# A change to a kernel

A Trainium2 kernel in raw Bass. Each change is traced through the code before it is run; then its result is given, and at the end why.

## The inputs

From the reference program:

~~~python
D_MODEL = 1024
BATCH = 1
SEQ = 512
DEPTH = 1
GRID_W = 64
CTX_LEN = 256
SSD_HEADS = 8
SSD_HEAD_DIM = 64
SSD_INNER = SSD_HEADS * SSD_HEAD_DIM
SSD_STATE = 64
SSD_GROUPS = 2
SSD_CONV = 5
SSD_XBC = SSD_INNER + 2 * SSD_GROUPS * SSD_STATE
SSD_COLS = SSD_INNER + SSD_XBC + 2 * SSD_HEADS
HG_HEADS = 4
HG_DK = 128
HG_DV = 128
HG_INNER = HG_HEADS * HG_DV
HG_COLS = 5 * HG_INNER
D_MIX = SSD_INNER + HG_INNER
IN_COLS = SSD_COLS + HG_COLS
CHUNK = 64
N_EXPERTS = 32
TOP_K = 4
D_FF = D_MODEL
SWIGLU_ALPHA = 1.702
SWIGLU_LIMIT = 7.0
MOE_BLOCK = 128
EPS = 1e-6
kernel_name = 'hybrid_ssd_hgrn2_moe_diffusion_block'
_drawn_inputs = setup_inputs
def setup_inputs(seed: int = 0) -> dict:
    key = jax.random.key(seed)
    ks = jax.random.split(key, 26)
    f32 = jnp.float32
    nrm = lambda k, shape, s: jax.random.normal(k, shape, f32) * s
    dt0 = jnp.exp(jax.random.uniform(ks[10], (DEPTH, 2, SSD_HEADS), f32, math.log(1e-3), math.log(1e-1)))
    return {
        'x': nrm(ks[0], (BATCH, SEQ, D_MODEL), 1.0),
        'c': nrm(ks[1], (BATCH, D_MODEL), 1.0),
        'ctx': nrm(ks[2], (BATCH, CTX_LEN, D_MODEL), 1.0),
        'c_ctx': nrm(ks[3], (D_MODEL,), 1.0),
        'ada_w': nrm(ks[4], (DEPTH, D_MODEL, 6 * D_MODEL), 0.5 * D_MODEL ** -0.5),
        'ada_b': nrm(ks[5], (DEPTH, 6 * D_MODEL), 0.02),
        'mix_pre_norm': 1.0 + nrm(ks[6], (DEPTH, D_MODEL), 0.02),
        'mix_post_norm': 1.0 + nrm(ks[7], (DEPTH, D_MODEL), 0.02),
        'w_in': nrm(ks[8], (DEPTH, D_MODEL, IN_COLS), D_MODEL ** -0.5),
        'w_out': nrm(ks[9], (DEPTH, D_MIX, D_MODEL), D_MIX ** -0.5),
        'ssd_conv_w': nrm(ks[11], (DEPTH, SSD_CONV, SSD_XBC), SSD_CONV ** -0.5),
        'ssd_conv_b': nrm(ks[12], (DEPTH, SSD_XBC), 0.02),
        'ssd_dt_bias': dt0 + jnp.log(-jnp.expm1(-dt0)),
        'ssd_a_log': jnp.log(jax.random.uniform(ks[13], (DEPTH, 2, SSD_HEADS), f32, 1.0, 16.0)),
        'ssd_d': 1.0 + nrm(ks[14], (DEPTH, SSD_HEADS), 0.1),
        'ssd_norm': 1.0 + nrm(ks[15], (DEPTH, SSD_INNER), 0.02),
        'hg_lb': 1.0 + nrm(ks[16], (DEPTH + 1, 2, HG_INNER), 0.1),
        'hg_norm': 1.0 + nrm(ks[17], (DEPTH, HG_INNER), 0.02),
        'ffn_pre_norm': 1.0 + nrm(ks[18], (DEPTH, D_MODEL), 0.02),
        'ffn_post_norm': 1.0 + nrm(ks[19], (DEPTH, D_MODEL), 0.02),
        'router_w': nrm(ks[20], (DEPTH, D_MODEL, N_EXPERTS), D_MODEL ** -0.5),
        'router_b': nrm(ks[21], (DEPTH, N_EXPERTS), 0.01),
        'moe_w1': nrm(ks[22], (DEPTH, N_EXPERTS, D_MODEL, 2 * D_FF), D_MODEL ** -0.5),
        'moe_b1': nrm(ks[23], (DEPTH, N_EXPERTS, 2 * D_FF), 0.02),
        'moe_w2': nrm(ks[24], (DEPTH, N_EXPERTS, D_FF, D_MODEL), D_FF ** -0.5),
        'moe_b2': nrm(ks[25], (DEPTH, N_EXPERTS, D_MODEL), 0.02),
    }
def setup_inputs(seed=0):
    import zlib
    import numpy as np
    out = dict(_drawn_inputs(seed))
    spreads = {}
    factors = {'ctx': 5.511,
     'c_ctx': 6.275,
     'mix_pre_norm': 2.938,
     'mix_post_norm': 3.113,
     'ssd_conv_b': 3.393,
     'ssd_norm': 4.904,
     'hg_lb': 8.0,
     'hg_norm': 5.884,
     'ffn_post_norm': 25.707,
     'router_b': 4.283,
     'moe_b1': 8.0,
     'moe_b2': 8.0,
     'ssd_d': 2.751}
    for name, (base, spread) in spreads.items():
        noise = np.random.default_rng([zlib.crc32(name.encode()), seed]).standard_normal(out[name].shape)
        drawn = base * np.exp(spread * noise) if base else spread * noise
        out[name] = __import__('jax').numpy.asarray(drawn.astype(out[name].dtype))
    for name, factor in factors.items():
        out[name] = (out[name] * factor).astype(out[name].dtype)
    return out
~~~

## The kernel

This version passes the check below. Parts that the changes do not touch are left out, as marked.

~~~python
from contextlib import ExitStack
import numpy as np
import concourse.bass as bass
from concourse import mybir
F32 = mybir.dt.float32
BF16 = mybir.dt.bfloat16
F16 = mybir.dt.float16
U32 = mybir.dt.uint32
ALU = mybir.AluOpType
ACT = mybir.ActivationFunctionType
AX = mybir.AxisListType.X
P = 128
D = 1024
# ... lines 14 to 17 left out
NL, NCX = SEQ // P, CTX // P
# ... lines 19 to 25 left out
NE, TOPK, DFF = 32, 4, 1024
# ... lines 27 to 29 left out
PAIRS = NE // 2
HEAVY, MID, LIGHT, SMALL = P, 3 * P // 4, P // 2, P // 4
N_HEAVY, N_SMALL = 6, 4
MOST = PAIRS + 21
NIT = MOST + 1
NCOL = 2 * NIT
# ... lines 36 to 58 left out
BACK1 = [("dt", 0), ("bl", 0), ("ds", 0), ("ada", 6), ("bc", 0), ("cl", 0), ("ada", 7)]
# ... lines 60 to 70 left out
def group(u):
    n = {"xl": "xs", "xc": "xs", "bl": "bcd", "bc": "bcd", "cl": "bcd", "dt": "bcd", "ds": "bcd"}.get(u[0], u[0])
# ... lines 73 to 79 left out
for _n, _w in (("c", 16), ("mpre", 8), ("fpre", 8), ("cw", 30), ("cb", 6), ("adb", 48)):
    CC[_n] = slice(_o, _o + _w)
# ... lines 82 to 104 left out
for _n, _w in (("krow", NE), ("kcol", 1), ("ecol", 1), ("trow", NCOL), ("mrow", NCOL), ("crow", NCOL), ("kfac", NCOL),
               ("steps", NL), ("edges", 3), ("heavy", 6 * NL), ("light", 6 * NL), ("small", 6 * NL), ("offh", 2), ("offl", 2), ("offs", 2)):
    RC[_n] = slice(_o, _o + _w)
    _o += _w
NRC = _o
def route_consts():
# ... lines 111 to 115 left out
    t[:NE, RC["ecol"]] = np.arange(NE)[:, None]
    n = np.arange(NCOL)
    i, odd = n // 2, n % 2
    base, over = i < PAIRS, (i >= PAIRS) & (odd == 0)
    t[:, RC["trow"]] = np.where(base, np.where(odd, np.where(i < N_SMALL, NE - N_SMALL + i, PAIRS - N_SMALL + i), i), -5)
    t[:, RC["mrow"]] = np.where(over, i - PAIRS, -5)
    t[:, RC["crow"]] = np.where(base, -1, np.where(over, -(1 + SMALL + MID * (i - PAIRS)), -1000))
    t[:, RC["kfac"]] = np.where(odd, np.where(i < N_SMALL, 4, 2), np.where(i < N_HEAVY, 1, 2))
    t[:, RC["steps"]] = SMALL + MID * np.arange(NL)[None, :]
    t[:, RC["edges"]] = [N_HEAVY, PAIRS, NE - N_SMALL]
# ... lines 126 to 134 left out
def program(nc, x, ctx_in, cols, rows, w_ada, w_in, w_out, w_rt, w1, w2, bb, cf_in, cu_in, rc_in, out):
    with ExitStack() as es:
        sems = {}
        def sem(n):
            if n not in sems:
                sems[n] = es.enter_context(nc.semaphore(n))
            return sems[n]
# ... lines 142 to 171 left out
        def at(o, n, pat=None, **kw):
            v = arena[:, o:o + n]
            return v.rearrange(pat, **kw) if pat else v
# ... lines 175 to 234 left out
        bpt = at(M0 + 5632, 1536).bitcast(BF16)
        BIASH, BIASL = slice(0, 3), slice(32, 35)
# ... lines 237 to 243 left out
        def rtake(n):
            rpos[0] += n
            assert rpos[0] <= M0 + 5632
            return rpos[0] - n
        identb, leb, onesb = [at(rtake(P // 2), P // 2).bitcast(BF16) for _ in range(3)]
        M3b, KMb = [at(rtake(NL * NE // 2), NL * NE // 2).bitcast(BF16).rearrange("p (c e) -> p c e", c=NL) for _ in range(2)]
        rc = at(rtake(NRC), NRC)
        rcv = {n: rc[:, s] for n, s in RC.items()}
# ... lines 252 to 259 stand in the diff
        nego, ecolh = [ecols[:, 12 + j:13 + j].bitcast(F16)[:, 0:1] for j in range(2)]
        rank0 = at(rtake(NL), NL)
        cuf = cu[:].rearrange("p m t -> p (m t)")
        Rk = cuf[:, 0:NL * NCOL].bitcast(F32).rearrange("p (c n) -> p c n", c=NL)
        KS = cuf[:, NL * NCOL:NL * NCOL + NL * NCOL // 2].bitcast(BF16).rearrange("p (c n) -> p c n", c=NL)
# ... lines 265 to 280 left out
        cnt_u = sb("cnt_u", [1, 2], U32)
        eid = sb("eid", [1, NCOL], U32)
# ... lines 283 to 287 left out
        ps = [pall[:, b, :] for b in range(8)]
# ... lines 289 to 293 left out
        bp_d = nc.dram_tensor("bp_d", (3, NE, 3 * D), BF16, kind="Internal").ap()
# ... lines 295 to 302 left out
            def done(ins, s):
                ins.then_inc(sem(s), 1)
                n[s] = n.get(s, 0) + 1
                eng.wait_ge(sem(s), n[s])
# ... lines 307 to 313 left out
        def pair(i, base=0):
            return lambda a, b: a * i + (a * base + b)
        SMALLS = [i < N_SMALL for i in range(N_HEAVY)] + [False]
        block = es.enter_context(nc.Block())
        @block.sync
        def _(sp):
# ... lines 320 to 324 left out
            def load(i):
                name, j = LOADS[i]
                for p in BEFORE[name, j] if i >= 4 else ():
                    sp.wait_ge(sem("unit_done"), LAST[p] + 1)
# ... lines 329 to 341 left out
                if LOADS[i - 2] in (("ada", 7), ("ada", 11)):
                    b = LOADS[i - 2][1] // 4 - 1
                    sp.wait_ge(sem("unit_read"), NU[LOADS[i - 2]] + 1)
# ... lines 345 to 353 left out
            sp.wait_ge(sem("x_turned"), 2 * NT)
# ... lines 355 to 358 left out
            sp.wait_ge(sem("unit_done"), 4)
            nc.sync.dma_start(bsrc[0:NE, :], bb).then_inc(sem("bias_src"), 16)
            sp.wait_ge(sem("bias_split"), 5)
            for r in range(3):
                nc.sync.dma_start(bp_d[r], bparts[0:NE, r, :]).then_inc(sem("bias_stored"), 16)
            for i in range(AT["v", 0], AT["z", 0] + 1):
                load(i)
            sp.wait_ge(sem("unit_done"), NU[BACK_G[-1]] + 1)
            sp.wait_ge(sem("conv_done"), len(CONVS))
            sp.wait_ge(sem("ada_out"), 16 * len(TAIL))
# ... lines 369 to 378 left out
            sp.wait_ge(sem("mix_turned"), NL)
# ... lines 380 to 383 left out
                return w1[e, r % 4] if r < 8 else w2[e, r - 8]
            def load_room(r, e):
                nc.sync.dma_start(room[r], weights(r, e).rearrange("a p (k n) -> p (a k) n", k=4)).then_inc(sem(f"room_in{r}"), 16)
# ... lines 387 to 404 stand in the diff
                sp.wait_ge(sem("xn_ready"), c + 1)
                nc.sync.dma_start(xn_d[c * P:(c + 1) * P, :], x1n[c]).then_inc(sem("rows_out"), 16)
                if c == 2:
                    sp.wait_ge(sem("unit_done"), len(UNITS))
                    for r in (1, 2):
                        load_room(r, FIRST_E)
                    load_half(3, 0, FIRST_E)
                    load_room(8, FIRST_E)
                    load_half(9, 0, FIRST_E)
            sp.wait_ge(sem("rows_out"), 32 * NL)
# ... lines 415 to 423 stand in the diff
                sp.wait_ge(sem("heavy_up"), n(8, 2 * r + 2))
                load_room(r, e)
            def load_down(e, n, o):
                for r in (8, 9):
                    sp.wait_ge(sem("down"), n(8, o + 2 * (r - 8) + 2))
                    load_room(r, e)
            def load_pair(n):
                el0, eh, el = [expert(n(2, j)) for j in (1, 2, 3)]
                for r in range(3):
# ... lines 433 to 450 stand in the diff
            load_down(expert(n(2, 1)), n, 0)
            sp.wait_ge(sem("heavy_up"), n(8, 8))
            nc.sync.dma_start(fx, x1_d.rearrange("(c p) n -> p c n", p=P)).then_inc(sem("res_in"), 16)
            nc.sync.dma_start(gw2, g_d.to_broadcast([P, D])).then_inc(sem("res_in"), 16)
            sp.wait_ge(sem("all_scattered"), 1)
# ... lines 456 to 458 left out
            for c in range(NL):
                sp.wait_ge(sem("out_ready"), c + 1)
                nc.sync.dma_start(out[c * P:(c + 1) * P, :], fo[:, c]).then_inc(sem("out_done"), 16)
            sp.wait_ge(sem("out_done"), 16 * NL)
        @block.tensor
        def _(pe):
            mm = nc.tensor.matmul
            tp = nc.tensor.transpose
            def unit(u):
# ... lines 468 to 492 left out
                if name == "dt":
                    for k in range(KD):
                        g = slice(32 * (k // 2), 32 * (k // 2) + 32)
# ... lines 496 to 499 left out
                if name == "ds":
# ... lines 501 to 552 left out
            def sums(c):
# ... lines 554 to 556 left out
                for d in range(2):
                    for h in range(HH):
                        sl = slice(h * HD, (h + 1) * HD)
# ... lines 560 to 562 left out
            for c in range(NL):
# ... lines 564 to 570 left out
                for L in range(8):
# ... lines 572 to 586 left out
                    if L == 3:
                        pe.wait_ge(sem("unit_read"), NU["v", c] + 1)
                        pe.wait_ge(sem("hkw"), HSUM[c + 1])
                        for d in HDIRS[c]:
                            for h in range(HH):
                                sl = slice(h * HD, (h + 1) * HD)
# ... lines 593 to 599 left out
                for h in range(HH):
                    sl = slice(h * HD, (h + 1) * HD)
# ... lines 602 to 607 left out
            for d in range(2):
# ... lines 609 to 618 left out
                for h in range(HH):
                    sl = slice(h * HD, (h + 1) * HD)
# ... lines 621 to 626 left out
            pe.wait_ge(sem("unit_read"), NU["ds", 0] + 1)
            for c in range(NL):
                if c >= 2:
                    pe.wait_ge(sem("o_sum"), c)
                for h in range(HH):
                    sl = slice(h * HD, (h + 1) * HD)
# ... lines 633 to 640 left out
            for d in range(2):
                sl = slice(8 * d, 8 * d + 8)
# ... lines 643 to 673 left out
            for n, (d, t) in enumerate(STEPS):
# ... lines 675 to 679 left out
                for g in range(SG):
                    o = ps[6 + d][64 * g:64 * g + 64, 0:256]
                    sl, sv = slice(64 * g, 64 * g + 64), slice(256 * g, 256 * g + 256)
# ... lines 683 to 695 left out
            def decays(m):
                c, g = m // 2, m % 2
                sl, gs = slice(c * P, (c + 1) * P), slice(64 * g, 64 * g + 64)
# ... lines 699 to 711 left out
            def scores(m):
                c, g = m // 2, m % 2
                sl, gs = slice(c * P, (c + 1) * P), slice(64 * g, 64 * g + 64)
# ... lines 715 to 721 left out
                for h in range(4 * g, 4 * g + 4):
                    hs = slice(h * 64, (h + 1) * 64)
# ... lines 724 to 782 left out
            last.then_inc(sem("route_step"), 1)
            for c in range(NL):
                last = mm(ps[1][0:NE, c * P:(c + 1) * P], M3b[:, c, :], identb, start=True, stop=True)
            last.then_inc(sem("route_step"), 1)
# ... lines 787 to 789 left out
            last.then_inc(sem("route_step"), 1)
            for c in range(NL):
                last = mm(ps[4][0:NE, c * P:(c + 1) * P], KMb[:, c, :], identb, start=True, stop=True)
            last.then_inc(sem("route_step"), 1)
# ... lines 794 to 802 left out
            def pick_first(b, h):
                for m in range(4):
                    for c in range(NL):
# ... lines 806 to 811 stand in the diff
            mm(ps[0][0:NE, NE + 1:NE + 2], lt[0:NE, 0:NE], ovn, start=True, stop=True)
            mm(ps[0][0:1, NE + 2:NE + 3], ovn, ones[0:NE, 0:1], start=True, stop=True).then_inc(sem("route_step"), 1)
            pe.wait_ge(sem("route_kept"), 2)
            pick_first(1, 1)
            pe.wait_ge(sem("chosen"), 4)
            for c in range(NL):
                o = ps[5][:, c * NCOL:(c + 1) * NCOL]
                mm(o, xrank[:, c * P:(c + 1) * P], pall_, start=True, stop=False)
                mm(o, nego.to_broadcast([NE, P]), pover, start=False, stop=True)
                mm(ps[6][:, c * NCOL:(c + 1) * NCOL], kmt[:, c * P:(c + 1) * P], pall_, start=True, stop=True)
            mm(ps[0][0:1, 64:64 + NCOL], ecolh, pall_, start=True, stop=True).then_inc(sem("route_step"), 1)
            mids = pe.value_load(cnt_u[0:1, 0:1], min_val=PAIRS - N_HEAVY, max_val=MOST - N_HEAVY)
            pe.wait_ge(sem("pm_ready"), 1)
            find_slots(rselH)
            pe.wait_ge(sem("routed"), 1)
# ... lines 827 to 829 left out
            def turn_heavy():
                for h in range(2):
                    for m in range(4):
                        last = tp(ps[2 + h][:, m * P:(m + 1) * P], xg[:, (4 * h + m) * P:(4 * h + m + 1) * P], ident)
                    last.then_inc(sem("xg_turned"), 1)
            def turn_light():
                for k in range(KD):
                    last = tp(ps[6][:, k * LIGHT:(k + 1) * LIGHT], xg[0:LIGHT, k * P:(k + 1) * P], ident[0:LIGHT, 0:LIGHT])
                last.then_inc(sem("xg_turned"), 1)
# ... lines 839 to 884 left out
            def bias_small(b, o, w):
                for g in range(4):
                    last = mm(ps[b][32 * g:32 * g + 32, 0:w], ones3[BIASL, 0:SMALL], bpt[BIASL, o + g * w:o + (g + 1) * w],
                              start=True, stop=False)
                return last
            def bias_heavy(b, o):
                for n2 in range(2):
                    last = mm(ps[b + n2], ones3[BIASH], bpt[BIASH, o + n2 * 512:o + (n2 + 1) * 512], start=True, stop=False)
                return last
            def bias_light(b, o):
                for g in range(2):
                    last = mm(ps[b][64 * g:64 * g + 64], ones3[BIASL, 0:LIGHT], bpt[BIASL, o + g * 512:o + (g + 1) * 512],
# ... lines 897 to 912 left out
            def bias_mid(b, o):
                for g in range(2):
                    mm(ps[b][64 * g:64 * g + 64], ones3[BIASH, 0:64], bpt[BIASH, o + g * 512:o + (g + 1) * 512], start=True, stop=False)
            def bias_rest(b, o, w):
                for g in range(4):
                    last = mm(ps[b][32 * g:32 * g + 32, 0:w], ones3[BIASH, 0:32], bpt[BIASH, o + g * w:o + (g + 1) * w],
# ... lines 919 to 931 left out
            def do_heavy(n, small, mid_next, first):
                pe.wait_ge(sem("xgT_ready"), n(3, 2))
                pe.wait_ge(sem("biasH_in"), n(16, 16))
                bias_heavy(0, 0)
                for s in range(4):
# ... lines 937 to 939 left out
                    if first and s == 0:
                        pe.wait_ge(sem("pm_ready"), 2)
                        find_slots(rselS)
                pe.wait_ge(sem("pm_ready"), n(2, 3))
# ... lines 944 to 956 left out
                bias_heavy(4, 2048).then_inc(sem("bias_free"), 1)
# ... lines 958 to 973 left out
                pe.wait_ge(sem("biasL_in"), n(16, 16))
# ... lines 975 to 987 left out
            def do_mid(n):
                pe.wait_ge(sem("xgT_ready"), n(3, 2))
                pe.wait_ge(sem("biasH_in"), n(16, 16))
# ... lines 991 to 996 left out
                pe.wait_ge(sem("pm_ready"), n(2, 3))
# ... lines 998 to 1011 left out
                pe.wait_ge(sem("biasL_in"), n(16, 16))
# ... lines 1013 to 1023 left out
                bias_rest(5, 2048, 256).then_inc(sem("bias_free"), 1)
# ... lines 1025 to 1029 left out
            def do_small(n, rsel):
                pe.wait_ge(sem("pm_ready"), n(2, 4))
# ... lines 1032 to 1037 left out
                bias_small(4, 2048, 256).then_inc(sem("bias_free"), 1)
# ... lines 1039 to 1043 left out
            def do_light(n):
                pe.wait_ge(sem("pm_ready"), n(2, 4))
# ... lines 1046 to 1057 left out
                bias_light(4, 2048).then_inc(sem("bias_free"), 1)
# ... lines 1059 to 1071 left out
            for i in range(N_HEAVY):
                n = pair(i)
                do_heavy(n, SMALLS[i], i + 1 == N_HEAVY, i == 0)
# ... lines 1075 to 1078 left out
            with pe.Fori(0, mids) as i:
                n = pair(i, N_HEAVY)
# ... lines 1081 to 1089 left out
        def _(act):
# ... lines 1091 to 1095 left out
            def read(u):
# ... lines 1097 to 1128 left out
                elif name == "ds":
# ... lines 1130 to 1181 left out
            act.wait_ge(sem("bias_stored"), 48)
# ... lines 1183 to 1249 left out
            for c in range(NL):
                for h in range(HH):
                    sl = slice(h * HD, (h + 1) * HD)
# ... lines 1253 to 1309 left out
            act.wait_ge(sem("route_step"), 2)
            A(kept, ps[1][0:NE, :], ACT.Copy).then_inc(sem("route_kept"), 1)
            act.wait_ge(sem("route_step"), 4)
            A(kmt, ps[4][0:NE, :], ACT.Copy).then_inc(sem("route_kept"), 1)
# ... lines 1314 to 1319 stand in the diff
                    last = A(xgT[:, k, :], ps[b + h][:, m * P:(m + 1) * P], ACT.Identity, bias=mf[:, k:k + 1], scale=Af[:, k:k + 1])
                last.then_inc(sem("xgT_ready"), 1)
            def spread_light():
# ... lines 1323 to 1336 left out
                act.wait_ge(sem("act_turned"), n + 1)
                A(aTL[:, 4 * hf:4 * hf + 4, :].rearrange("p (g j) t -> p g j t", g=2),
                  ps[6 + hf][:, 0:256].rearrange("p (j g t) -> p g j t", j=2, g=2), ACT.Copy).then_inc(sem("aT_ready"), 1)
# ... lines 1340 to 1346 stand in the diff
                A(aT[:, 0:4, 0:64].rearrange("p (g j) t -> p g j t", g=2),
                  ps[6][:, 0:256].rearrange("p (j g t) -> p g j t", j=2, g=2), ACT.Copy).then_inc(sem("aT_ready"), 1)
            def keep_rest(n):
# ... lines 1350 to 1352 left out
                A(aT[:, :, 64:MID].rearrange("p (g j) t -> p g j t", g=4),
                  ps[7][:, 256:512].rearrange("p (j g t) -> p g j t", j=2, g=4), ACT.Copy).then_inc(sem("aT_ready"), 1)
            def see_light(n):
# ... lines 1356 to 1361 stand in the diff
            def do_light(n):
                gate_light(n(4, 3))
                keep_light(0, n(4, 3))
                act.wait_ge(sem("xg_turned"), n(3, 4))
                spread_heavy(0)
                gate_light(n(4, 4))
# ... lines 1368 to 1373 stand in the diff
            def do_small(n):
                gate_light(n(4, 4), 2)
                act.wait_ge(sem("act_turned"), n(4, 5))
                A(aTL[:, :, 0:SMALL].rearrange("p (g j) t -> p g j t", g=4),
                  ps[6][:, 0:256].rearrange("p (j g t) -> p g j t", j=2, g=4), ACT.Copy).then_inc(sem("aT_ready"), 2)
# ... lines 1379 to 1384 stand in the diff
            for i in range(N_HEAVY):
                n = pair(i)
                for hf in range(2):
# ... lines 1388 to 1395 left out
            with act.Fori(0, mids) as i:
                n = pair(i, N_HEAVY)
                gate_light(n(4, 1))
                see_light(n)
                keep_mid(n(4, 1))
                gate_heavy(n(4, 2))
                keep_rest(n(4, 2))
                keep_y(n, 768)
                do_light(n)
            for c in range(NL):
                act.wait_ge(sem("f_sum"), c + 1)
                A(junk2[:, 512:D], fo[:, c, 512:D], ACT.Square, accum_out=ss[:, 0, 4 + c:5 + c])
                act.wait_ge(sem("rows_summed"), NL + c + 2)
                done(A(junk2[:, 0:512], ps[c], ACT.Square, accum_out=ss[:, 0, c:c + 1]), "r_sq")
                act.wait_ge(sem("r_ms"), NT + 2 * NL + c + 1)
                A(ss[:, 2, c:c + 1], ss[:, 1, c:c + 1], ACT.Sqrt, scale=1.0 / D).then_inc(sem("r_rt"), 1)
        @block.vector
        def _(v):
            tt, ts, stt, cp = nc.vector.tensor_tensor, nc.vector.tensor_scalar, nc.vector.scalar_tensor_tensor, nc.vector.tensor_copy
            done = chained(v)
            def mean(s, col, width, count):
                v.wait_ge(sem(f"{s}_sq"), count)
                done(ts(ss[:, 1, col], ss[:, 0, col], 1.0 / width, EPS, ALU.mult, ALU.add), f"{s}_ms")
# ... lines 1419 to 1422 left out
            def norm_x(t):
                mean("r", slice(t, t + 1), D, t + 1)
                done(ts(xt[:, t, :], xt[:, t, :], ss[:, 1, t:t + 1], None, ALU.mult), "x_normed")
            def store_x(t):
                for h in range(2):
                    v.wait_ge(sem("x_turned"), 2 * t + h + 1)
                    ks = slice(4 * h, 4 * h + 4)
                    to = hT[:, ks, t * P:(t + 1) * P] if t < NCX else hN[:, ks, (t - NCX) * P:(t - NCX + 1) * P]
                    done(cp(to, ps[5 + (2 * t + h) % 2].rearrange("p (k t) -> p k t", k=4)), "h_read")
# ... lines 1432 to 1443 left out
            for k in range(KD):
                for s, o in ((1, hT[:, k, 0:CTX]), (0, hT[:, k, CTX:CTX + SEQ])):
                    last = ts(o, o, Am[:, k, s:s + 1], mcol[:, k, s:s + 1], ALU.mult, ALU.add)
# ... lines 1447 to 1450 left out
            done(ts(oml, lbr, -1.0, 1.0, ALU.mult, ALU.add), "v_chain")
            def split_bias(n):
# ... lines 1453 to 1455 left out
                if n % 2 == 0:
                    done(cp(bparts[0:NE, r, :], b), "bias_split")
# ... lines 1458 to 1461 left out
            def forget(u):
# ... lines 1463 to 1467 left out
                done(ts(kd, ld, -1.0, 1.0, ALU.mult, ALU.add), "f_ready")
            for u in HEAD:
                if u[0] == "q":
                    v.wait_ge(sem("unit_read"), NU[u] + 1)
                    done(ts(qT[:, u[1]], qT[:, u[1]], HD ** -0.5, None, ALU.mult), "v_chain")
# ... lines 1473 to 1475 left out
            done(nc.vector.tensor_reduce(quad[:], ident.rearrange("p (g j) -> p j g", g=4), AX, ALU.add), "v_chain")
            lv = 0
            def conv(m):
                cw, cb = colv[:, CC["cw"]], colv[:, CC["cb"]]
                r = raw[:, m % 2]
                done(ts(cv[:, m, :], r[:, 0:CW], cw[:, 5 * m:5 * m + 1], cb[:, m:m + 1], ALU.mult, ALU.add), "v_chain")
# ... lines 1482 to 1484 left out
            for c in range(NL):
                cs = slice(c * P, (c + 1) * P)
# ... lines 1487 to 1503 left out
                def multiply(L, lv):
# ... lines 1505 to 1507 left out
                    fl, _ = halves(kT[:, 0], s)
                    _, br = halves(kT[:, 1], s)
# ... lines 1510 to 1512 left out
                def keep(L, lv):
                    v.wait_ge(sem("level_done"), lv + 1)
                    src = ps[5 + lv % 2].rearrange("p (h t) -> p h t", h=HH)
                    if L == 0:
                        ins = cp(scr, src)
# ... lines 1518 to 1524 left out
                for d in range(2):
                    v.wait_ge(sem("kt_done"), 2 * c + d + 1)
                    done(cp(kT[:, d].rearrange("p h t -> p (h t)"), ps[5 + d]), "kt_read")
                for L in range(8):
# ... lines 1529 to 1539 left out
                    if L == 1:
                        v.wait_ge(sem("hd_done"), HSUM[c + 1])
                        for d in range(2):
                            v.wait_ge(sem("g_read"), 2 * c + d + 1)
                            cp(ea[:, d, c, :], eG[:, d, :, (P - 1, 0)[d]])
# ... lines 1545 to 1556 left out
            ts(nidb, ident, -2.0 ** 100, None, ALU.mult)
            cp(gtb, gt)
            done(cp(ltb, lt), "v_chain")
# ... lines 1560 to 1566 left out
            v.wait_ge(sem("unit_read"), NU["ds", 0] + 1)
            done(tt(r0, r0, row["dtb"].unsqueeze(1).to_broadcast([P, NT, 16]), ALU.add), "v_chain")
            done(stt(t3, r0, -1.0, r0, ALU.mult, ALU.max), "dt_ready")
            done(ts(dt_, r0, 0.0, None, ALU.max), "v_chain")
            v.wait_ge(sem("hctx_done"), 2)
            for d in range(2):
                last = cp(vv[:, NL + d], ps[4 + d])
            done(last, "v_chain")
            v.wait_ge(sem("hu_read"), HSUM[NL])
            for j in range(NL - 1):
                for d, c in ((0, j), (1, NL - 1 - j)):
                    for h in range(HH):
                        sl = slice(h * HD, (h + 1) * HD)
# ... lines 1580 to 1584 left out
            for j, m in enumerate(CONVS):
                v.wait_ge(sem("unit_read"), NU[{4: ("bc", 0), 5: ("cl", 0)}.get(m, ("xc", m))] + 1)
                conv(m)
                if j == 1:
# ... lines 1589 to 1591 left out
                    done(ts(r0, dt_, 1e-37, None, ALU.max), "dt_ready")
            for t in range(NT):
                v.wait_ge(sem("xs_turned"), t + 1)
                cp(xs[:, t, :], ps[3 + 2 * (t % 2)])
                done(cp(Bt[:, t, :], ps[4 + 2 * (t % 2)][:, 0:P]), "xs_read")
# ... lines 1597 to 1608 left out
            def norm_o():
                v.wait_ge(sem("o_sq"), NL * HH)
                done(ts(so[:, 1], so[:, 0], 1.0 / HD, EPS, ALU.mult, ALU.add), "o_ms")
                v.wait_ge(sem("o_rt"), 1)
                done(nc.vector.reciprocal(so[:, 1], so[:, 2]), "v_chain")
            def finish_o(c):
                for h in range(HH):
                    sl = slice(h * HD, (h + 1) * HD)
# ... lines 1617 to 1620 left out
            def store_out(n):
                k, c = MIXES[n]
                v.wait_ge(sem("mix_turned"), n + 1)
                if k == "y":
                    last = cp(mixT[:, 0:4, c * P:(c + 1) * P], ps[3].rearrange("p (m t) -> p m t", m=4))
                else:
                    for m in range(4):
                        last = cp(perm(mixT[:, 4 + m, :], c), ps[3][:, m * P:(m + 1) * P].rearrange("p (g r) -> p g r", r=ROWS))
# ... lines 1629 to 1632 left out
            for n, (d, t) in enumerate(STEPS):
# ... lines 1634 to 1638 left out
                if t == 1:
                    done(cp(SS[:, d, d * (NL - 1), :], ps[6 + d][:, 0:256]), "su_read")
                else:
                    c = t - NCX
                    to = SS[:, d, c + 1 - 2 * d, :]
                    for g in range(SG):
                        gs = slice(64 * g, 64 * g + 64)
# ... lines 1646 to 1663 left out
            def combine(m):
                c, g = m // 2, m % 2
                o = slice(256 * g, 256 * g + 256)
# ... lines 1667 to 1676 left out
            def finish_y(c):
# ... lines 1678 to 1684 left out
                mean("y", slice(4 + c, 5 + c), SIN, c + 1)
# ... lines 1686 to 1696 left out
            def add_rows(c):
# ... lines 1698 to 1702 left out
                for h in range(2):
                    o = slice(512 * h, 512 * h + 512)
# ... lines 1705 to 1708 left out
                mean("r", slice(c, c + 1), D, n + 1)
                done(ts(x1n[c], x1[c], ss[:, 1, c:c + 1], None, ALU.mult), "xn_ready")
# ... lines 1711 to 1713 left out
            def choose(c):
                done(nc.vector.max(out=top[:, c], in_=lg[:, c]), "v_chain")
                done(nc.vector.max_index(topi[:, c], top[:, c], lg[:, c]), "v_chain")
                done(cp(topf[:, c], topi[:, c]), "v_chain")
                for k in range(TOPK):
                    last = ts(OH[:, c, k], iota[:, 0:NE], topf[:, c, k:k + 1], None, ALU.is_equal)
                done(last, "v_chain")
            def route_tables():
                v.wait_ge(sem("rc_in"), 16)
                for to, src in ((identb, ident), (leb, le), (onesb, ones), (offH, rcv["offh"]), (offL, rcv["offl"]), (offS, rcv["offs"])):
                    cp(to, src)
                for to, src in ((rselH, rcv["heavy"]), (rselL, rcv["light"]), (rselS, rcv["small"]), (rselM, rcv["light"])):
                    last = cp(to.rearrange("p c w -> p (c w)"), src)
# ... lines 1727 to 1758 left out
            def choose_heavy(n):
                cp(rselH[:, :, 5:6], KS[:, :, bass.ds(n, 1)])
                for c in range(NL):
                    last = ts(Pm[:, c, :], iota, Rk[:, c, bass.ds(n, 1)], None, ALU.is_equal)
                last.then_inc(sem("pm_ready"), 1)
            def pick_first():
                v.wait_ge(sem("route_first"), 1)
                done(tt(rank0, ps[5][:, 0:NL], M3b[:, :, 0], ALU.mult), "v_chain")
                for c in range(NL):
                    last = ts(Pmf[:, c, :], iota, rank0[:, c:c + 1], -1.0, ALU.subtract, ALU.is_equal)
                last.then_inc(sem("pick_ready"), 1)
            def choose_first():
                cp(rselH[:, :, 5:6], KMb[:, :, 0:1])
                last = cp(Pm, Pmf)
                last.then_inc(sem("pm_ready"), 1)
            def choose_light(n, small):
                w = 4 if small else 2
                cp((rselS if small else rselL)[:, :, 5:6], KS[:, :, bass.ds(n, 1)])
                for c in range(NL):
                    last = ts(Pm[:, c, :].rearrange("p (w t) -> p w t", w=w), iota[:, 0:P // w].unsqueeze(1).to_broadcast([P, w, P // w]),
                              Rk[:, c, bass.ds(n, 1)], None, ALU.is_equal)
                last.then_inc(sem("pm_ready"), 1)
            def choose_mid(n):
                cp(rselM[:, :, 5:6], KS[:, :, bass.ds(n, 1)])
                ts(rselS[:, :, 5:6], KS[:, :, bass.ds(n, 1)], 2.0, None, ALU.mult)
                for c in range(NL):
                    ts(Pm[:, c, :].rearrange("p (w t) -> p w t", w=2), iota[:, 0:64].unsqueeze(1).to_broadcast([P, 2, 64]),
                       Rk[:, c, bass.ds(n, 1)], None, ALU.is_equal)
                    last = ts(PmR[:, c, :].rearrange("p (w t) -> p w t", w=4), iota[:, 64:MID].unsqueeze(1).to_broadcast([P, 4, 32]),
                              Rk[:, c, bass.ds(n, 1)], None, ALU.is_equal)
                last.then_inc(sem("pm_ready"), 1)
# ... lines 1790 to 1794 left out
            def number_mid(n):
                v.wait_ge(sem("slots_done"), n)
                nc.vector.tensor_reduce(fsum, ps[7][:, 0:12].rearrange("p (a w) -> p a w", a=4), AX, ALU.add).then_inc(sem("slot_sum"), 1)
                v.wait_ge(sem("slot_sum"), n)
# ... lines 1799 to 1822 stand in the diff
            done(stt(nego, ovs, float(MID), hv, ALU.mult, ALU.subtract), "v_chain")
            done(tt(ove, ovs, ovn, ALU.add), "v_chain")
            done(ts(pover, rcv["mrow"][0:NE], ovs, None, ALU.is_ge), "v_chain")
            done(stt(pover, rcv["mrow"][0:NE], ove, pover, ALU.is_lt, ALU.mult), "v_chain")
# ... lines 1827 to 1838 stand in the diff
            number(ixH, offH, 1)
            def swiglu(b, w, n, by=1):
                u = pall[:, b:b + w, :].rearrange("p b (n w) -> p b n w", w=2)
                g3, l3 = [a[:, 0:256 * w].rearrange("p (b n) -> p b n", b=w) for a in (glu, lin)]
                v.wait_ge(sem("act_turned"), n)
                ts(g3, u[:, :, :, 0], LIMIT, None, ALU.min).then_inc(sem("glu_ready"), by)
                ts(l3, u[:, :, :, 1], LIMIT, -LIMIT, ALU.min, ALU.max).then_inc(sem("u_read"), by)
# ... lines 1846 to 1854 left out
            done(nc.vector.tensor_reduce(gsum[:].rearrange("p c a -> p (c a)"), gate[:], AX, ALU.add), "v_chain")
            done(nc.vector.reciprocal(gsum[:], gsum[:]), "v_chain")
            done(tt(gate[:], gate[:], gsum[:].to_broadcast([P, NL, TOPK]), ALU.mult), "v_chain")
            def keep_slots(n, to, ix):
                v.wait_ge(sem("heavy_moved"), n(1, 1))
                v.wait_ge(sem("idx_ready"), n(2, 1))
                cp(to, ix).then_inc(sem("sp_ready"), 1)
                v.wait_ge(sem("sp_ready"), n(2, 1))
            def do_light(n, small, next_small):
                v.wait_ge(sem("light_moved"), n(1, 1))
                v.wait_ge(sem("idx_ready"), n(2, 2))
                cp(spL[:], ixL[:, 1:2]).then_inc(sem("sp_ready"), 1)
# ... lines 1867 to 1878 left out
            for i in range(N_HEAVY):
                n = pair(i)
                keep_slots(n, spH[:], ixH[:, 1:2])
                if i + 1 < N_HEAVY:
# ... lines 1883 to 1887 left out
                if i + 1 < N_HEAVY:
# ... lines 1889 to 1894 left out
            mids = v.value_load(cnt_u[0:1, 0:1], min_val=PAIRS - N_HEAVY, max_val=MOST - N_HEAVY)
            with v.Fori(0, mids) as i:
                n = pair(i, N_HEAVY)
# ... lines 1898 to 1905 left out
            for c in range(NL):
                for k in range(TOPK):
                    last = ts(dg[:, c, k, :], ident, gate[:, c, k:k + 1], None, ALU.mult)
            last.then_inc(sem("gates_ready"), 1)
            for c in range(NL + 1):
                if c < NL:
                    v.wait_ge(sem(f"fin_in{c}"), 16)
                    o = fo[:, c, 512:D]
                    done(ts(o, fin[c][:, 0, 512:D], gate[:, c, 0:1], None, ALU.mult), "v_chain")
# ... lines 1915 to 1917 left out
                if c:
                    n, o = NT + 2 * NL + c, fo[:, c - 1]
                    r = slice(c - 1, c)
# ... lines 1921 to 1929 left out
        def _(pool):
            def gather(ix, n):
                pool.indirect_dma_start(xg[0:n], None, xn_d, bass.IndirectOffsetOnAxis(ap=ix[0:n, 0:1], axis=0),
# ... lines 1933 to 1935 left out
            pool.wait_ge(sem("rows_out"), 32 * NL)
            pool.wait_ge(sem("idx_ready"), 2)
            gather(ixL, SMALL)
            pool.wait_ge(sem("routed"), 1)
            mids = pool.value_load(cnt_u[0:1, 0:1], min_val=PAIRS - N_HEAVY, max_val=MOST - N_HEAVY)
            def gather_first(n, mid):
                pool.wait_ge(sem("idx_ready"), n(2, 3))
                pool.wait_ge(sem("xg_turned"), n(3, 3))
                pool.sem_inc(sem("moving"), 1)
                gather(ixH, MID if mid else HEAVY)
            def scatter(g, ix, src):
                to = yp_d.rearrange("a (g n) -> (a g) n", g=g) if g > 1 else yp_d
                return pool.indirect_dma_start(to, bass.IndirectOffsetOnAxis(ap=ix, axis=0), src, None,
# ... lines 1949 to 1960 left out
            def move_second(n, small, next_small):
                pool.wait_ge(sem("idx_ready"), n(2, 4))
                pool.wait_ge(sem("xg_turned"), n(3, 5))
# ... lines 1964 to 1972 left out
            for i in range(N_HEAVY):
                n = pair(i)
                gather_first(n, i + 1 == N_HEAVY)
                scatter_first(n, False, n(16, 16))
                move_second(n, SMALLS[i], SMALLS[i + 1])
            with pool.Fori(0, mids) as i:
                n = pair(i, N_HEAVY)
                gather_first(n, True)
                scatter_first(n, True, pair(i)(32, 16 * N_HEAVY + 32))
                move_second(n, False, False)
            pool.sem_inc(sem("all_scattered"), 1)
def kernel(x, c, ctx, c_ctx, ada_w, ada_b, mix_pre_norm, mix_post_norm, w_in, w_out, ssd_conv_w, ssd_conv_b, ssd_dt_bias,
# ... lines 1985 to 2001 left out
    wi = np.concatenate([wi[:, :, o:o + n].reshape(P, -1) for o, n in sorted(COL.values())], 1)
# ... lines 2003 to 2013 left out
    program(nc, out=out, **args)
    r = run_bass_kernel_spmd(nc, [arrays], core_ids=[0])
    return np.asarray(r.results[0]["out"]).reshape(1, SEQ, D)
~~~

## The check

Each version is built for the chip and then run in the instruction-level simulator with its race detector on. The run must end, and the outputs must be finite and agree with the reference within bounds. A version can fail by a data race, a semaphore race, a deadlock, NaN or inf, wrong values, a read of memory that it has not written, or a refusal by the build. The simulator fills memory that was never written with NaN and refuses most reads of bytes that still belong to an earlier tile. The race detector takes semaphore waits and drains, with what follows from them, as order. Queue order serves between TensorE's matmuls and transposes, except in the row-tile case below; on another engine it does not order a compute instruction's write after an earlier compute instruction's read, whatever the distance. It also counts as data races, when nothing orders them, two engines on one PSUM bank and 32-partition quadrant, reads included; two matmuls from different row tiles of one tiling mode into one bank and quadrant; and two Pool instructions in which different Q7 cores both read or both write the same 16 partitions, the cores being counted from each operand's start partition. A wait on an engine's compute instruction covers its earlier compute instructions. Most reads of SBUF or PSUM bytes last written under another tensor's name are refused, padding included.

## Change 1, to the kernel above

~~~diff
--- before.py
+++ after.py
@@ -252,8 +252,7 @@
         kept = at(rtake(SEQ), SEQ)[0:NE]
         xrank, kmt = [at(rtake(SEQ // 2), SEQ // 2).bitcast(F16)[0:NE] for _ in range(2)]
         krow, cmp = [at(rtake(NE), NE)[0:NE] for _ in range(2)]
-        pmain = at(rtake(NCOL), NCOL)[0:NE]
-        pover, pall_ = [at(rtake(NCOL // 2), NCOL // 2).bitcast(F16)[0:NE] for _ in range(2)]
+        pmain, pover, pall_ = [at(rtake(NCOL // 2), NCOL // 2).bitcast(F16)[0:NE] for _ in range(3)]
         ecols = at(rtake(16), 16)[0:NE]
         kcol, order, hv, dd, ovn, ovs, ove, hvn = [ecols[:, j:j + 1] for j in range(8)]
         cm4 = ecols[:, 8:8 + NL]
@@ -387,18 +386,12 @@
             def load_half(r, j, e):
                 nc.sync.dma_start(wr[2 * r + j], weights(r, e)[:, :, 2048 * j:2048 * j + 2048].rearrange("a p (k n) -> p (a k) n", k=2))\
                   .then_inc(sem(f"room_in{r}"), 16)
-            def load_bias_heavy(e):
-                nc.sync.dma_start(bpt[BIASH, :], bp_d[:, e, :].rearrange("r a n -> r (a n)")).then_inc(sem("biasH_in"), 16)
-            def load_bias_light(e):
-                nc.sync.dma_start(bpt[BIASL, :], bp_d[:, e, :].rearrange("r a n -> r (a n)")).then_inc(sem("biasL_in"), 16)
             FIRST_E = slice(0, 1)
             sp.wait_ge(sem("gates_ready"), 1)
             nc.sync.dma_start(g_d, gw[0:1, 1, :]).then_inc(sem("g_out"), 16)
             load_room(0, FIRST_E)
             load(AT["out", 1])
             nc.sync.dma_start(rc, rc_in).then_inc(sem("rc_in"), 16)
-            sp.wait_ge(sem("bias_stored"), 48)
-            load_bias_heavy(FIRST_E)
             for c in range(NL):
                 sp.wait_ge(sem("x1_ready"), c + 1)
                 nc.sync.dma_start(x1_d[c * P:(c + 1) * P, :], x1[c]).then_inc(sem("rows_out"), 16)
@@ -415,9 +408,6 @@
             sp.wait_ge(sem("rows_summed"), NL + 1)
             for r, j in ((3, 1), (9, 1)):
                 load_half(r, j, FIRST_E)
-            sp.wait_ge(sem("routed"), 1)
-            sp.wait_ge(sem("rows_out"), 32 * NL)
-            last = sp.value_load(cnt_u[0:1, 1:2], min_val=PAIRS - 1, max_val=MOST - 1)
             def expert(n):
                 return bass.ds(sp.value_load(eid[0:1, bass.ds(n, 1)], min_val=0, max_val=NE - 1), 1)
             def load_heavy(r, e, n):
@@ -433,18 +423,20 @@
                     load_heavy(r, eh, n)
                 load_down(el0, n, 0)
                 load_heavy(3, eh, n)
-                sp.wait_ge(sem("bias_free"), n(2, 1))
-                load_bias_heavy(eh)
                 for r in range(4, 8):
                     sp.wait_ge(sem("light_up"), n(8, 2 * (r - 4) + 2))
                     load_room(r, el)
-                sp.wait_ge(sem("bias_free"), n(2, 2))
-                load_bias_light(el)
                 load_down(eh, n, 4)
+            sp.wait_ge(sem("ids_ready"), 1)
             el = expert(1)
-            load_bias_light(el)
-            for r in range(4, 8):
+            for r in (4, 7, 5, 6):
+                if r == 5:
+                    sp.wait_ge(sem("xg_turned"), 2)
+                if r == 6:
+                    sp.wait_ge(sem("pm_ready"), 1)
                 load_room(r, el)
+            sp.wait_ge(sem("routed"), 1)
+            last = sp.value_load(cnt_u[0:1, 1:2], min_val=PAIRS - 1, max_val=MOST - 1)
             with sp.Fori(0, last) as i:
                 load_pair(pair(i))
             n = pair(last)
@@ -806,6 +798,8 @@
                         last = mm(ps[b][:, m * P:(m + 1) * P], x1n[c][:, (4 * h + m) * P:(4 * h + m + 1) * P], Pmf[:, c, :],
                                   start=c == 0, stop=c == NL - 1)
                 last.then_inc(sem("xg_turned"), 1)
+            pe.wait_ge(sem("sorted"), 1)
+            mm(ps[0][0:1, 64:64 + 2 * PAIRS], ecolh, pmain[:, 0:2 * PAIRS], start=True, stop=True).then_inc(sem("route_step"), 1)
             pe.wait_ge(sem("pick_ready"), 1)
             pick_first(3, 0)
             pe.wait_ge(sem("chosen"), 3)
@@ -1314,6 +1308,18 @@
             act.wait_ge(sem("top_sub"), 1)
             A(gate[:].rearrange("p c k -> p (c k)"), gate[:].rearrange("p c k -> p (c k)"), ACT.Exp).then_inc(sem("top_exp"), 1)
             act.sem_inc(sem("y_ready"), 1)
+            def expert(n):
+                return bass.ds(act.value_load(eid[0:1, bass.ds(n, 1)], min_val=0, max_val=NE - 1), 1)
+            def load_bias_heavy(e):
+                nc.scalar.dma_start(bpt[BIASH, :], bp_d[:, e, :].rearrange("r a n -> r (a n)")).then_inc(sem("biasH_in"), 16)
+            def load_bias_light(e):
+                nc.scalar.dma_start(bpt[BIASL, :], bp_d[:, e, :].rearrange("r a n -> r (a n)")).then_inc(sem("biasL_in"), 16)
+            def next_bias_heavy(n):
+                act.wait_ge(sem("bias_free"), n(2, 1))
+                load_bias_heavy(expert(n(2, 2)))
+            def next_bias_light(n):
+                act.wait_ge(sem("bias_free"), n(2, 2))
+                load_bias_light(expert(n(2, 3)))
             def spread_heavy(h, b=2):
                 for m in range(4):
                     k = 4 * h + m
@@ -1340,7 +1346,10 @@
             for h in range(2):
                 act.wait_ge(sem("xg_turned"), h + 1)
                 spread_heavy(h, 3 - 3 * h)
+            act.wait_ge(sem("bias_stored"), 48)
+            load_bias_heavy(slice(0, 1))
             act.wait_ge(sem("routed"), 1)
+            load_bias_light(expert(1))
             mids = act.value_load(cnt_u[0:1, 0:1], min_val=PAIRS - N_HEAVY, max_val=MOST - N_HEAVY)
             def keep_mid(n):
                 act.wait_ge(sem("act_turned"), n + 1)
@@ -1356,6 +1365,7 @@
                 act.wait_ge(sem("xg_turned"), n(3, 3))
                 spread_light()
             def keep_y(n, w=D):
+                next_bias_heavy(n)
                 act.wait_ge(sem("down"), n(8, 4))
                 act.wait_ge(sem("light_moved"), n(1, 1))
                 A(yv[:, 0:w], pall[:, 4:6, :].rearrange("p b n -> p (b n)")[:, 0:w], ACT.Copy).then_inc(sem("y_ready"), 1)
@@ -1368,6 +1378,7 @@
                 keep_light(1, n(4, 4))
                 act.wait_ge(sem("xg_turned"), n(3, 5))
                 spread_heavy(1)
+                next_bias_light(n)
                 act.wait_ge(sem("down"), n(8, 8))
                 act.wait_ge(sem("heavy_moved"), n(1, 2))
                 A(yv[:, 0:512], ps[4], ACT.Copy).then_inc(sem("y_ready"), 1)
@@ -1379,6 +1390,7 @@
                 for h in range(2):
                     act.wait_ge(sem("xg_turned"), n(3, 4 + h))
                     spread_heavy(h)
+                next_bias_light(n)
                 act.wait_ge(sem("down"), n(8, 8))
                 act.wait_ge(sem("heavy_moved"), n(1, 2))
                 A(yv[:, 0:256], ps[4][:, 0:256], ACT.Copy).then_inc(sem("y_ready"), 1)
@@ -1799,24 +1811,26 @@
                 for p, a in ((slice(0, 64), 0), (slice(64, MID), 2)):
                     tt(ixH[p, 0:1], fsum[p, a:a + 1], offM[p, a:a + 1], ALU.add)
                 tt(ixM[:], fsum.rearrange("p (a b) -> p a b", b=2)[:, :, 1], offM.rearrange("p (a b) -> p a b", b=2)[:, :, 1], ALU.add)                  .then_inc(sem("idx_ready"), 1)
-            pick_first()
+            cp(ecolh, rcv["ecol"][0:NE])
             v.wait_ge(sem("route_step"), 1)
             done(stt(krow, ps[0][0:NE, 0:NE], float(NE), rcv["krow"][0:NE], ALU.mult, ALU.add), "v_chain")
             done(stt(kcol, ps[0][0:NE, NE:NE + 1], float(NE), rcv["kcol"][0:NE], ALU.mult, ALU.add), "v_chain")
             done(ts(cmp, krow, kcol, None, ALU.is_gt), "v_chain")
             done(nc.vector.tensor_reduce(order, cmp, AX, ALU.add), "v_chain")
+            ts(pmain, rcv["trow"][0:NE], order, None, ALU.is_equal).then_inc(sem("sorted"), 1)
+            pick_first()
+            v.wait_ge(sem("route_step"), 5)
+            cp(eid[:, 0:2 * PAIRS], ps[0][0:1, 64:64 + 2 * PAIRS]).then_inc(sem("ids_ready"), 1)
             done(ts(cm3, rcv["edges"][0:NE], order, None, ALU.is_gt), "v_chain")
             done(nc.vector.tensor_reduce(hvn, cm3, AX, ALU.add), "v_chain")
             done(stt(dd, hvn, -float(SMALL), ps[0][0:NE, NE:NE + 1], ALU.mult, ALU.add), "v_chain")
             done(ts(cm4, rcv["steps"][0:NE], dd, None, ALU.is_lt), "v_chain")
             done(nc.vector.tensor_reduce(ovn, cm4, AX, ALU.add), "chosen")
             ts(hv, hvn, float(SMALL), None, ALU.mult)
-            cp(ecolh, rcv["ecol"][0:NE])
-            done(ts(pmain, rcv["trow"][0:NE], order, None, ALU.is_equal), "v_chain")
             v.wait_ge(sem("route_step"), 3)
             v.wait_ge(sem("route_kept"), 1)
             done(tt(xrank, ps[2][0:NE, :], kept, ALU.mult), "v_chain")
-            v.wait_ge(sem("route_step"), 5)
+            v.wait_ge(sem("route_step"), 6)
             done(cp(ovs, ps[0][0:NE, NE + 1:NE + 2]), "v_chain")
             ts(cnt_u[:, 0:1], ps[0][0:1, NE + 2:NE + 3], float(PAIRS - N_HEAVY), None, ALU.add)
             ts(cnt_u[:, 1:2], ps[0][0:1, NE + 2:NE + 3], float(PAIRS - 1), None, ALU.add)
@@ -1827,12 +1841,12 @@
             done(tt(pall_, pmain, pover, ALU.add), "chosen")
             done(tt(gate[:], top[:, :, 0:TOPK], top[:, :, 0:1].to_broadcast([P, NL, TOPK]), ALU.subtract), "top_sub")
             choose_first()
-            v.wait_ge(sem("route_step"), 6)
+            v.wait_ge(sem("route_step"), 7)
             done(tt(Rk, ps[5][:, 0:NL * NCOL].rearrange("p (c n) -> p c n", c=NL),
                     rcv["crow"].unsqueeze(1).to_broadcast([P, NL, NCOL]), ALU.add), "v_chain")
             done(tt(KS, ps[6][:, 0:NL * NCOL].rearrange("p (c n) -> p c n", c=NL),
                     rcv["kfac"].unsqueeze(1).to_broadcast([P, NL, NCOL]), ALU.mult), "v_chain")
-            done(cp(eid[:], ps[0][0:1, 64:64 + NCOL]), "v_chain")
+            done(cp(eid[:, 2 * PAIRS:NCOL], ps[0][0:1, 64 + 2 * PAIRS:64 + NCOL]), "v_chain")
             v.wait_ge(sem("g_out"), 16)
             v.sem_inc(sem("routed"), 1)
             v.memset(xg, 0.0)
~~~

### Trace

1. Hunks in diff order.
- `pmain` becomes F16 and shrinks from NCOL to NCOL/2 words; `ecols` and `rank0` shift down.
- SP loses both bias loaders, the first heavy bias load and its wait for `bias_stored`.
- SP's waits for `routed` and a second `rows_out` go; `routed` returns after rooms 4, 7, 5, 6.
- `load_pair` loses its two bias loads. The first light expert is read after `ids_ready`.
- PE gains a matmul into `ps[0][0:1, 64:96]`, after `sorted`, with a `route_step` increment.
- Act gains the bias DMAs, `next_bias_heavy` in `keep_y`, and `next_bias_light` in `do_light` and `do_small`.
- Vector moves `ecolh`, `pmain` and `pick_first`, writes `eid` in two parts, and waits for `route_step` 5, 6, 7.

2. Sizes. MOST = 16+21 = 37, NIT = 38, NCOL = 76, 2*PAIRS = 32. The three F16 tensors take 3*38 = 114 words against 76+38+38 = 152, so the scratch shrinks by 38 words and the `rtake` assertion still holds. `ecolh` is one F16 in word 13 of `ecols`, still 4-byte aligned.

3. New matmul operands. `ecolh` is [32,1] F16, `pmain[:, 0:32]` is [32,32] F16, and the output is [1,32] in fp32 at bytes 256 to 384 of bank 0. Expert numbers 0..31 and the zeros and ones are exact in F16. `cp(ecolh, ...)` and the `pmain` compare both precede or carry `sorted`, and `pe.wait_ge(sem("sorted"), 1)` covers the earlier copy. `order` is closed by its `done`. The copy's source `rc` was awaited in `route_tables`. Closed.

4. Does `start=True` on bank 0 harm the counts in columns 0..32? It clears written bits and not data, as the Trainium skill's PSUM page states. Those groups are complete, and the later read of `ps[0][0:NE, NE:NE + 1]` for `dd` gets its data.

5. Bank 0 collisions. Vector's reads for `krow` and `kcol` are each followed by a wait before `sorted`, so the new matmul comes after them. Vector next reads bank 0 after `route_step` 5. PE meanwhile runs `pick_first(3, 0)` into bank 3 and touches bank 0 again only after `chosen` 3, whose instruction follows the `eid` copy and the `dd` read. The overflow matmuls give step 6, and vector then reads `ovs` and the counts. The last bank 0 write follows `chosen` 4, and step 7 covers it. No overlap.

6. Counts of `route_step`. The printed increments are 1 to 4 before the new one, then 5, 6 and 7. Act waits for 2 and 4, unaffected. Vector's waits moved from 5 and 6 to 6 and 7. They match.

7. Cycle from moving `pick_first`? Vector now waits for `route_step` 1 first. PE emits steps 1 to 4 ahead of its `pick_ready` wait, then waits for `sorted`, which vector gives before `pick_first`. PE then waits for `pick_ready`, which vector gives before waiting for step 5. Step 5 does not need `pick_ready`. No cycle. Lines 794 to 802 are left out. `rank0` reads `ps[5]`, which PE rewrites only after `chosen` 4.

8. `pmain` is consumed by `tt(pall_, pmain, pover, ...)` without its own `done`. Vector waited for step 5 in between, which followed PE's `sorted` wait. `hv` lost the `done` after it, but `done(tt(xrank, ...))` follows before `nego` reads it. Both are ordered.

9. `eid`. The first copy writes entries 0..31, and `ids_ready` releases SP, which reads entry 1. The second copy writes 32..75, disjoint bytes. Act and the SP loop read only after `routed`. For columns below 32, `mrow` is -5, so `pover` is 0 and `pall_` equals `pmain`: the early values are the same.

10. SP waits. The removed `rows_out` wait repeats the one printed before it. The removed `bias_stored` wait guarded DRAM `bp_d`; Act waits for 48 itself, once earlier and once before the load. Later SP work follows `xn_ready`, which rests on Act's progress past that wait.

11. Rooms 4 to 7 before `routed`. Room 5 waits for `xg_turned` 2, after PE's reads of `x1n` and `Pmf`; room 6 waits for `pm_ready` 1, after `choose_first` read `KMb` and `Pmf`. Rooms 4 and 7 come after step 5 on PE, hence after steps 1 to 4. The layout of the rooms is left out, so no overlap can be named.

12. First bias load. Act issues it after both `spread_heavy` calls, later than SP did; PE waits for `biasH_in` 16, so timing alone changes. PE's `find_slots` and turns precede no Act wait that needs the bias. The light load follows `routed`.

13. Steady state. For pair 0, `next_bias_heavy` waits for `bias_free` 1 and loads entry 2; `next_bias_light` waits for 2 and loads entry 3. `load_pair` took `eh` and `el` from the same indices. For pair 6 the values are 13 with entry 14, and 14 with entry 15. PE's `bias_free` increment sits on the matmul that opens the down group, ahead of `down` n(8,4) or n(8,8), so Act's new wait comes due earlier than its next wait. No cycle. Only one load per semaphore is in flight, since PE consumed the previous one.

14. Last trip. Act runs 6+mids = 16+ov pairs, SP only `last` = 15+ov. So Act issues two loads more, for the pair after the last. Largest i is 36: entries 74 and 75, inside 76 and written. Their `pall_` columns are zero, giving expert 0, a legal slice. `bias_free` reaches n(2,1) and n(2,2) there too. Nobody waits for these DMAs.

15. Could they collide with final buffers? They write `bpt` at M0+5632. `fx`, `gw2`, `fo`, `dg` and `fin` have hidden addresses, so a conflict is not shown. This is the riskiest unseen point.

16. Act now does about 14 `value_load`s with 12 in the unrolled pairs; register supply is something the Trainium skill does not say. The DMAs are plain and same-dtype, which Act may issue.

17. Weighing. Bank, semaphore and operand checks all close. What remains are hidden addresses for the early rooms and for the unawaited final bias loads. The riskiest printed access is the new bank 0 matmul, closed by `pe.wait_ge(sem("sorted"), 1)` and `chosen` 3. The forecast is a pass; a data race is the likeliest alternative.

Verdict before the run: it passes the check (chance of passing: 72 in 100).

### Result

The version failed with a semaphore race.

~~~text
SemaphoreRace: The program ends on core 0 but no engine of the core is ordered after these semaphore increments. Wait for each on core 0 before the program ends (a plain Pool drain also waits for Pool's own DMAs):
  semaphore $209 biasH_in: Activation (I-4554) (incremented it to 272)
  semaphore $216 biasL_in: Activation (I-4610) (incremented it to 272)
~~~

## Trying a fix

Step 14 found the two loads that nobody awaits. `biasH_in` and `biasL_in` each reach 16 * (1 + 16) = 272, from Activation I-4554 and I-4610, while the last pair's `n(16, 16)` on PE is 256. Act, which issued them, must wait for the full count before it ends.

~~~diff
--- before.py
+++ after.py
@@ -1415,4 +1415,7 @@
                 keep_y(n, 768)
                 do_light(n)
+            n = pair(mids, N_HEAVY)
+            act.wait_ge(sem("biasH_in"), n(16, 16))
+            act.wait_ge(sem("biasL_in"), n(16, 16))
             for c in range(NL):
                 act.wait_ge(sem("f_sum"), c + 1)
~~~

With `mids` at 10, `n(16, 16)` is 16 * 10 + 16 * 6 + 16 = 272, so both waits count every load at any `mids`. The loads need only `bias_free`, which PE has given by then, so no deadlock follows. SP already forms waits from `pair(last)` after its own loop. The remaining risk is a hidden final buffer that overlaps `bpt`; the message named none. Chance of passing: 88 in 100.

The patched version passed the check.

The run confirms that both counts are reached and awaited, and in the simulator no hidden final buffer clashed with the two surplus loads; the patched version was not run on a chip. The patch cures the fault. The try's sentence that Act "must wait" is too strict: a wait on any engine that covers both increments before the program ends would serve. The patch also orders Activation's last squares after both loads. The same waits after Activation's final loop would not add that order, and stopping the bias loads one pair short would remove the surplus.

## Why change 1 failed

The message's rule decides: some engine must be ordered after every DMA's increment before the program ends, whether or not the data is used. Before the change `with sp.Fori(0, last)` ran one trip fewer than the pairs, so TensorE's own waits covered every bias load.

Harm on a chip is unclear and not run. The Trainium skill's DMA page wants a DMA's semaphore to be 0 at first use, which a late increment could spoil.

The trace in hindsight. Step 14 reached the fact and stopped: "Nobody waits for these DMAs." Step 15 then asked only whether their bytes "collide with final buffers", and step 17 turned that into "the unawaited final bias loads" among its hidden addresses. It was assumed that a DMA whose data nobody needs also needs no wait. Step 17's claim that the semaphore checks "all close" was therefore false. The printed code points to it: one load on each semaphore is left over for any `mids`, unless a left-out line waits for it, and the message shows that none does. The kernel's own ending, `sp.wait_ge(sem("out_done"), 16 * NL)`, shows the habit of draining a DMA semaphore.

Step 13's "PE consumed the previous one" holds, and it covers all loads except the last.

Step 16 undercounted: the printed `expert(n(2, 2))` and `expert(n(2, 3))` in the loop add two value loads to the 14 if each unrolled pair also makes two. Nothing in the result depends on that.

To carry over. When a prefetch moves from a loop that stops one trip early into one that runs every trip, compare the total increments of its DMA semaphore with the highest value any engine waits for. A surplus load needs a wait before the program ends (for Pool's own DMAs a plain Pool drain serves too), even if its data is unused.
